# A change to a kernel

A Trainium2 kernel in raw Bass. Each change is traced through the code before it is run; then its result is given, and at the end why.

## The inputs

From the reference program:

~~~python
D_MODEL = 1024
BATCH = 1
SEQ = 256
DEPTH = 1
NORM_EPS = 1e-6
N_BRANCHES = 4
BRANCH_WIDTH = 512
D_FF = 4 * D_MODEL
Q_BLOCK = 128
DN_HEADS = 4
DN_HEAD_DIM = 128
DN_CONV = 4
DN_CHUNK = 64
MLA_HEADS = 4
MLA_Q_RANK = 256
MLA_KV_RANK = 128
MLA_NOPE = 128
MLA_ROPE = 64
MLA_V = 128
MLA_QK_DIM = MLA_NOPE + MLA_ROPE
ROPE_THETA = 10000.0
SG_GROUPS = 4
SG_GROUP_DIM = 128
SG_CHUNK = 128
FOX_HEADS = 4
FOX_HEAD_DIM = 128
IN_SPLITS = (
    3 * DN_HEADS * DN_HEAD_DIM,
    DN_HEADS * DN_HEAD_DIM,
    DN_HEADS,
    DN_HEADS,
    MLA_Q_RANK,
    MLA_KV_RANK,
    MLA_ROPE,
    SG_GROUPS * SG_GROUP_DIM,
    SG_GROUPS * SG_GROUP_DIM,
    3 * FOX_HEADS * FOX_HEAD_DIM,
    FOX_HEADS,
    N_BRANCHES * D_MODEL,
)
D_IN = sum(IN_SPLITS)
DEPTH_2 = 2
PLE_DIM = 256
N_EVEN = (DEPTH_2 + 1) // 2
N_ODD = DEPTH_2 // 2
SSD_HEADS = 16
SSD_HEAD_DIM = 64
SSD_INNER = SSD_HEADS * SSD_HEAD_DIM
SSD_GROUPS = 2
SSD_HPG = SSD_HEADS // SSD_GROUPS
SSD_STATE = 128
def setup_inputs(seed=0):
    out = dict(first_inputs(seed))
    for name, value in second_inputs(seed + 1).items():
        if name != "x":
            out[name + "_2"] = value
    return out
def setup_inputs(seed=0):
    import zlib
    import numpy as np
    out = dict(_drawn_inputs(seed))
    spreads = {}
    factors = {'mla_q_norm_g': 5.233,
     'mla_kv_norm_g': 3.37,
     'mla_qk_q_g': 5.053,
     'mla_qk_k_g': 5.242,
     'fox_q_norm_g': 4.035,
     'fox_k_norm_g': 4.323,
     'ssd_conv_b_2': 8.0,
     'ssd_d_2': 47.886,
     'ssd_norm_w_2': 200.0,
     'b_qkv_2': 8.0,
     'attn_sinks_2': 8.0,
     'b_o_2': 5.099,
     'b_ple_gate_2': 8.0,
     'dn_a_log': 32.6,
     'sg_v_norm_g': 3.476,
     'dn_dt_bias': 8.0,
     'dn_out_norm_g': 3.189}
    for name, (base, spread) in spreads.items():
        noise = np.random.default_rng([zlib.crc32(name.encode()), seed]).standard_normal(out[name].shape)
        drawn = base * np.exp(spread * noise) if base else spread * noise
        out[name] = jnp.asarray(drawn.astype(out[name].dtype))
    for name, factor in factors.items():
        out[name] = (out[name] * factor).astype(out[name].dtype)
    return out
~~~

## The kernel

This version passes the check below. Parts that the changes do not touch are left out, as marked.

~~~python
from contextlib import ExitStack
import numpy as np
import concourse.bass as bass
from concourse import mybir
F32 = mybir.dt.float32
F32R = mybir.dt.float32r
I32 = mybir.dt.int32
ACT = mybir.ActivationFunctionType
ALU = mybir.AluOpType
AX_X = mybir.AxisListType.X
P = 128
TOK = 256
NT = TOK // P
D = 1024
KD = D // P
BANK = 512
NEG = -1.0e30
DN_H = 4
DH = 128
W = 512
# ... lines 21 to 24 left out
(O_DN, O_Z, O_A, O_B, O_CQ, O_CKV, O_KR, O_SU, O_SV, O_FOX, O_FF, O_GATE) = (
    [sum(IN_SIZES[:i]) for i in range(len(IN_SIZES))])
ABC = O_SU - O_A
SSD_H, SSD_D, SSD_N, SSD_G = 16, 64, 128, 2
# ... lines 29 to 31 left out
PLE = 256
AH, AKV, AD = 16, 4, 64
# ... lines 34 to 39 stand in the diff
APART = 4
AHEAD = SPLIT - 1
# ... lines 42 to 48 stand in the diff
        g.append((n, "w_in", KD, O_DN + j * W, W, "F"))
    g.append(("abc", "w_in", KD, O_A, ABC + DN_H, "T"))
    g.append(("z", "w_in", KD, O_Z, W, "T"))
# ... lines 52 to 70 left out
    for c in range(2):
        g.append((f"wo{c}", "w_out", KD, c * W, W, "T"))
    for c in range(DFF // W):
        g.append((f"f1_{c}", "w_ff1", KD, c * W, W, "F"))
# ... lines 75 to 84 stand in the diff
    for part, k0 in (("a", KD), ("b", 0)):
        for c in range(2):
            g.append((f"mo{c}{part}", "w_out_mix", KD, c * W, W, "T", k0))
# ... lines 88 to 106 left out
    chunks, units, left = {}, [], [0, 0]
    for n, (name, w, kt, c0, width, mode, *k0) in enumerate(g):
        first, k0 = len(units), k0[0] if k0 else 0
# ... lines 110 to 113 left out
        chunks[name] = (n, first, len(units), kt, width, mode, left[n % 2])
# ... lines 115 to 118 left out
def turn_plan():
    plan, at = {}, 0
# ... lines 121 to 126 left out
def const_table():
    i = np.arange(P)
    same = (i[:, None] // 64) == (i[None, :] // 64)
    parts = {
        "eps6": np.full((P, 1), 1e-6),
        "eps5": np.full((P, 1), 1e-5),
# ... lines 133 to 139 stand in the diff
        "open": np.zeros((P, P)),
        "causal1": np.where(i[None, :] <= i[:, None], 0.0, NEG),
# ... lines 142 to 151 stand in the diff
        at += a.shape[1]
        cols.append(np.asarray(a, np.float32))
    return np.ascontiguousarray(np.concatenate(cols, axis=1))
# ... lines 155 to 161 left out
def starts(table):
    out, at = {}, 0
# ... lines 164 to 167 left out
def build(nc, a, out):
    chunks, units = gemm_plan()
# ... lines 170 to 173 left out
    C = CONST
    ctx = ExitStack()
    with ctx:
# ... lines 177 to 184 left out
        XThi = sb("XThi", [P, KD, TOK], F32R)
        XTlo = sb("XTlo", [P, KD, TOK], F32R)
# ... lines 187 to 194 left out
        logit = sb("logit", [P, NT, 16])
        sp_y = sb("sp_y", [P, NT, 16])
# ... lines 197 to 202 left out
        def con(name):
            at, n = C[name]
            return ct[:, at:at + n]
        ident = con("ident")
# ... lines 207 to 210 left out
        def headv(name):
            at = head_at[name]
            return heads[:, at:at + dict(HEADS)[name]]
# ... lines 214 to 235 left out
        gcs = sb("gcs", [P, 4, 4], where=m1)
# ... lines 237 to 251 left out
        dn = sb("dn", [P, 13, 1024], where=m1a)
# ... lines 253 to 284 left out
        PThi = sb("PThi", [P, 2, TOK], F32R)
        PTlo = sb("PTlo", [P, 2, TOK], F32R)
        dtv = sb("dtv", [P, NT, SSD_H])
        da = sb("da", [P, NT, SSD_H])
        ea2 = sb("ea2", [P, SSD_H])
# ... lines 290 to 305 left out
        zz = sb("zz", [P, NT, D], where=m3)
# ... lines 307 to 338 left out
        scale = dn[:, 9, 0:NT * P].rearrange("p (t s) -> p t s", t=NT)
        d_sq = dn[:, 7:9, :].rearrange("p a b -> p (a b)")
# ... lines 341 to 349 stand in the diff
        pm = ctx.enter_context(nc.psum_tensor("pm", [P, 4, BANK], F32))
        names = """p0_in f_rows x_in x1_in id_in r_in eye c_in k_in w_hi w_lo w_used evac0 evac1 t_pe t_hi t_lo rstd xn cols dn_sq
            dn_l2 dn_rn dn_qkn sp_in sp_e dn_g dn_gc dn_gcs dn_gex dn_rows dn_e0 dn_egr dn_e dn_kk dn_lt dn_kv
# ... lines 353 to 359 stand in the diff
        s_raw = [sem(f"s_raw{i}") for i in range(RAW)]
        evac = (S["evac0"], S["evac1"])
        def evac_at(name):
            return evac[chunks[name][0] % 2], chunks[name][6]
        arrived, per_slot = [], [0] * RAW
        for u, (w, k, nk, c0, width) in enumerate(units):
            per_slot[u % RAW] += len(pieces(c0, width))
            arrived.append(per_slot[u % RAW])
        def landed(name):
            return chunks[name][2]
        def begun(name, n):
            return chunks[name][1] + n
        def branch_tiles(i):
            at = 4 * (0, 0, 1, 1)[i]
            return slice(at, at + 4)
        def accT(name):
            n, _, _, _, w, _, _ = chunks[name]
            return acc[:, n % 2, :, 0:w]
# ... lines 378 to 385 left out
        def heads_tiles(br, st):
            at = branch_tiles((1, 3)[st // 2]).start + 2 * (st % 2)
            return br[:, at:at + 2, :].rearrange("p a b -> p (a b)")
        def score_side(st, i):
            at = 3 * P + 8 * i
# ... lines 391 to 396 stand in the diff
        @block.sync
        def _(sp_):
            sp_.dma_start(X[:, 0, :], a["x"][0:P, :]).then_inc(S["x_in"], 16)
            sp_.dma_start(X[:, 1, :], a["x"][P:2 * P, :]).then_inc(S["x1_in"], 16)
            for u, (w, k, nk, c0, width) in enumerate(units):
# ... lines 402 to 405 left out
                at = 0
                for col, n in pieces(c0, width):
                    src = a[w][k * P:(k + nk) * P, col:col + n].rearrange("(k p) n -> p k n", p=P)
                    sp_.dma_start(raw[:, u % RAW, 0:nk, at:at + n], src).then_inc(s_raw[u % RAW], 16)
# ... lines 410 to 413 left out
            for t in range(NT):
                sp_.wait_ge(S["x_end"], 4 + t)
                sp_.dma_start(rows_out[:, t, W:D], X[:, t, W:D]).then_inc(S["out_done"], 16)
            sp_.wait_ge(S["out_done"], 48)
        @block.gpsimd
        def _(pool):
            for u, (w, k, nk, c0, width) in enumerate(units):
                pool.wait_ge(S["w_hi"], u + 1)
                nc.gpsimd.tensor_tensor(wlo[:, u % SPLIT, 0:nk, 0:width], raw[:, u % RAW, 0:nk, 0:width],
                                        whi[:, u % SPLIT, 0:nk, 0:width].bitcast(F32),
                                        ALU.subtract).then_inc(S["w_lo"], 1)
        @block.scalar
        def _(act):
            seq = [0]
            def link(ins):
                seq[0] += 1
                ins.then_inc(S["act_seq"], 1)
                act.wait_ge(S["act_seq"], seq[0])
            def fn(out_, in_, func, **k):
                return nc.scalar.activation(out_, in_, func, **k)
            def logs():
                nc.scalar.preload_act_table_set("natural_log_exp_and_others")
            split = [0]
            def high_halves(until):
                while split[0] < min(until, len(units)):
                    u = split[0]
                    w, k, nk, c0, width = units[u]
                    act.wait_ge(s_raw[u % RAW], 16 * arrived[u])
                    if u >= SPLIT:
                        act.wait_ge(S["w_used"], u - SPLIT + 1)
                    fn(whi[:, u % SPLIT, 0:nk, 0:width], raw[:, u % RAW, 0:nk, 0:width],
                       ACT.Copy).then_inc(S["w_hi"], 1)
                    split[0] += 1
# ... lines 447 to 449 left out
            def leave(name, out_, func=ACT.Copy):
                ready(name)
                view = accF(name) if chunks[name][5] == "F" else accT(name)
                fn(out_, view, func).then_inc(evac_at(name)[0], 1)
            def turn(name, hi, gain=None, first=0, stop=None):
                g0, n, nf = turns[name]
                for g in range(first, n if stop is None else stop):
                    k = min(2, nf - 2 * g)
                    act.wait_ge(S["t_pe"], g0 + g + 1)
                    bank = pm[:, (g0 + g) % 4, 0:k * TOK].rearrange("p (f t) -> p f t", t=TOK)
                    if gain is None:
                        fn(hi[:, 2 * g:2 * g + k, :], bank, ACT.Copy).then_inc(S["t_hi"], 1)
                    else:
                        for f in range(k):
                            last = fn(hi[:, 2 * g + f, :], bank[:, f, :], ACT.Copy, scale=gain(2 * g + f))
                        last.then_inc(S["t_hi"], 1)
            def turn_tile(name, hi, t):
                g0 = turns[name][0]
                for h in range(2):
                    g = g0 + 2 * t + h
                    act.wait_ge(S["t_pe"], g + 1)
                    bank = pm[:, g % 4, :].rearrange("p (f t) -> p f t", t=P)
# ... lines 472 to 487 left out
            rstd(rs[:, 0:NT], ss[:, 0:NT], D, eps6).then_inc(S["rstd"], 1)
            act.wait_ge(S["cols"], 1)
            fn(colA[:], pm[:, 0, 0:n_a], ACT.Copy)
            fn(colB[:], pm[:, 0, P:P + n_b], ACT.Copy).then_inc(S["cols"], 1)
            act.wait_ge(S["cols"], 2)
# ... lines 493 to 512 left out
            fn(abc[:], accT("abc")[:, :, 0:ABC], ACT.Copy).then_inc(evac_at("abc")[0], 1)
# ... lines 514 to 527 left out
            logs()
            act.wait_ge(S["dn_gcs"], 1)
# ... lines 530 to 536 stand in the diff
            leave("fq", fx[:, :, 0:W])
            high_halves(begun("fk", 3) + AHEAD)
            leave("fk", fx[:, :, W:2 * W])
# ... lines 540 to 546 stand in the diff
            fn(merged[:], fx[:, :, 0:D], ACT.Square).then_inc(S["f_sq"], 1)
            act.wait_ge(S["dn_uw"], 1)
            fn(d_u, pm[:, 0:2, :].rearrange("p a b -> p (a b)"), ACT.Copy)
            fn(d_w, pm[:, 2:4, :].rearrange("p a b -> p (a b)"), ACT.Copy).then_inc(S["dn_uws"], 1)
            nc.scalar.preload_act_table_set("natural_log")
            act.wait_ge(S["f_ss"], 1)
            link(fn(rs1[:, 0:16], ss1[:, 0:16], ACT.Ln, scale=1.0 / DH, bias=eps6))
            logs()
            fn(rs1[:, 0:16], rs1[:, 0:16], ACT.Exp, scale=-0.5).then_inc(S["f_rn"], 1)
# ... lines 556 to 598 left out
            fn(BRhi[:, branch_tiles(2), :].rearrange("p a b -> p (a b)"),
               pm[:, 0:2, :].rearrange("p a b -> p (a b)"), ACT.Copy).then_inc(S["s_hi"], 1)
# ... lines 601 to 689 left out
            rstd(rs[:, 0:NT], ss[:, 0:NT], D, eps6).then_inc(S["rstd"], 1)
            high_halves(landed("f1_0") + AHEAD)
            act.wait_ge(S["r_row"], 1)
            fn(rb[:], pm[:, 0, 0:TOK], ACT.Copy).then_inc(S["r_rowc"], 1)
            for c in range(DFF // W):
                high_halves(landed(f"f1_{c}") + AHEAD)
                act.wait_ge(S["f1_r"], c + 1)
                if c >= 1:
                    act.wait_ge(S["f1_lo"], c)
                link(fn(f1s[:], f1r[:], ACT.Square))
                fn(FFhi[:, 4 * c:4 * c + 4, :], f1s[:], ACT.Copy).then_inc(S["f1_hi"], 1)
# ... lines 701 to 704 left out
            act.dma_start(pin[:], a["p0"].rearrange("(t p) d -> p t d", p=P)).then_inc(S["p_in"], 16)
            high_halves(landed("f2_1") + AHEAD)
            turn("x3", XThi, first=2)
            high_halves(landed("xbc1") + AHEAD)
# ... lines 709 to 730 stand in the diff
                act.wait_ge(S["b_yd"], b + 1)
                t, cols = b // 2, slice((b % 2) * W, (b % 2 + 1) * W)
                return fn((xe, hst)[t][:, cols], yd[:, t, cols], ACT.Square, accum_out=ss[:, b:b + 1])
            for hb in range(8):
                act.wait_ge(S["b_e0"], hb + 1)
# ... lines 736 to 743 stand in the diff
                if hb in (4, 6):
# ... lines 745 to 748 left out
            for c in range(2):
# ... lines 750 to 752 left out
                fn(BYhi[:, 8 + 4 * c:12 + 4 * c, :], accF(f"sb{c}"), ACT.Copy).then_inc(S["c_hi"], 1)
# ... lines 754 to 764 left out
            def feed_forward(i):
# ... lines 766 to 775 left out
                for c in range(-(-DFF2 // W)):
# ... lines 777 to 783 left out
                    fn(Hhi[:, 4 * c:4 * c + nf, :], fh[:, 0:nf, :], ACT.Copy).then_inc(S["h_hi"], 1)
# ... lines 785 to 861 left out
        def _(v):
            seq = [0]
            V = nc.vector
            def link(ins):
                seq[0] += 1
                ins.then_inc(S["dve_seq"], 1)
                v.wait_ge(S["dve_seq"], seq[0])
            def turn(name, hi, lo, gain=None, first=0, stop=None):
                g0, n, nf = turns[name]
                for g in range(first, n if stop is None else stop):
                    k = min(2, nf - 2 * g)
                    v.wait_ge(S["t_hi"], g0 + g + 1)
                    bank = pm[:, (g0 + g) % 4, 0:k * TOK].rearrange("p (f t) -> p f t", t=TOK)
                    if gain is None:
                        V.tensor_tensor(lo[:, 2 * g:2 * g + k, :], bank, hi[:, 2 * g:2 * g + k, :].bitcast(F32),
                                        ALU.subtract).then_inc(S["t_lo"], 1)
                    else:
                        for f in range(k):
                            last = V.scalar_tensor_tensor(
                                out=lo[:, 2 * g + f, :], in0=bank[:, f, :], scalar=gain(2 * g + f),
                                in1=hi[:, 2 * g + f, :].bitcast(F32), op0=ALU.mult, op1=ALU.subtract)
                        last.then_inc(S["t_lo"], 1)
# ... lines 884 to 911 left out
            def softplus_tail(x, y, n, bank, first=64, step=64):
                at = [bank[:, first + step * i:first + step * i + NT * n].rearrange("p (t h) -> p t h", t=NT) for i in range(3)]
                z, p, o = at[0:3]
                zs_, z2 = (b[:, :, 0:n] for b in (sp_z, sp_z2))
                link(V.tensor_scalar(z, y, 2.0, None, ALU.add))
                link(V.reciprocal(z, z))
                V.tensor_tensor(zs_, z, y, ALU.mult)
                link(V.tensor_tensor(p, z, y, ALU.mult))
                link(V.tensor_tensor(z2, p, zs_, ALU.mult))
                link(V.tensor_scalar(p, z2, 1.0 / 17, 1.0 / 15, ALU.mult, ALU.add))
                link(V.tensor_tensor(p, p, z2, ALU.mult))
                for k in (13, 11, 9, 7, 5, 3):
                    link(V.scalar_tensor_tensor(out=p, in0=p, scalar=1.0 / k, in1=z2, op0=ALU.add, op1=ALU.mult))
                V.tensor_scalar(sp[:, :, 0:n], x, 0.0, None, ALU.max)
                link(V.scalar_tensor_tensor(out=p, in0=p, scalar=1.0, in1=zs_, op0=ALU.add, op1=ALU.mult))
                link(V.scalar_tensor_tensor(out=o, in0=p, scalar=2.0, in1=sp[:, :, 0:n], op0=ALU.mult, op1=ALU.add))
                return o
# ... lines 929 to 948 left out
            for i, turn_at in ((0, 0.25), (1, 0.0)):
# ... lines 950 to 952 left out
                parts = (6.28125, 0.00193500518798828125, 2 * np.pi - 6.28125 - 0.00193500518798828125)
# ... lines 954 to 981 left out
            v.wait_ge(S["w_used"], landed("abc"))
# ... lines 983 to 997 left out
            softplus = softplus_tail(logit[:, :, 0:8], sp_y[:, :, 0:8], 8, free, 0, 16)
# ... lines 999 to 1007 left out
            V.tensor_tensor(kT, pm[:, 2:4, :].rearrange("p a b -> p (a b)"), kT, ALU.mult).then_inc(S["dn_qkn"], 1)
# ... lines 1009 to 1012 left out
            link(V.tensor_copy(gcs[:, 0:2, :], sums[:, 0:2, :]))
            V.tensor_tensor(gcs[:, 2:4, :], sums[:, 2:4, :], gcs[:, 0:2, :], ALU.subtract).then_inc(S["dn_gcs"], 1)
# ... lines 1015 to 1039 stand in the diff
            V.tensor_tensor(ht(d_kbe), kp, heads_of(gex[:, 2]), ALU.mult)
# ... lines 1041 to 1064 stand in the diff
                if s == 2:
                    v.wait_ge(*evac_at("z"))
                    V.tensor_tensor(zs[:].rearrange("p t (k s) -> p t k s", s=P),
# ... lines 1068 to 1076 stand in the diff
            u4 = d_u.rearrange("p (h t s) -> p h t s", h=4, t=NT)
            vn4 = d_vn.rearrange("p (h t s) -> p h t s", h=4, t=NT)
            for n in range(4):
                t, r = n // 2, 64 * (n % 2)
                if n == 0:
                    v.wait_ge(S["dn_uws"], 1)
# ... lines 1083 to 1089 left out
                if n == 0:
                    V.tensor_copy(d_s, pm[:, 3, :]).then_inc(S["sc_s"], 1)
                    v.wait_ge(S["f_rn"], 1)
                    V.tensor_tensor(fx[:, :, 0:D].rearrange("p t (k d) -> p t k d", d=DH),
                                    fx[:, :, 0:D].rearrange("p t (k d) -> p t k d", d=DH),
                                    rs1[:, 0:16].rearrange("p (t k) -> p t k", t=NT).unsqueeze(3)
                                    .to_broadcast([P, NT, 8, DH]), ALU.mult).then_inc(S["f_xn"], 1)
# ... lines 1097 to 1139 left out
            for g in range(4):
                half = pm[:, g // 2, (g % 2) * TOK:(g % 2 + 1) * TOK].rearrange("p (n t) -> p n t", n=NT)
# ... lines 1142 to 1235 left out
            def added(name, c):
                v.wait_ge(S["w_used"], landed(name))
                x = X[:, :, c * W:(c + 1) * W]
                V.tensor_tensor(x, accT(name), x, ALU.add).then_inc(evac_at(name)[0], 1)
# ... lines 1240 to 1248 left out
            for c in range(DFF // W):
                v.wait_ge(S["w_used"], landed(f"f1_{c}"))
                if c >= 1:
                    v.wait_ge(S["f1_hi"], c)
# ... lines 1253 to 1256 left out
                V.engine_nop().then_inc(S["f1_r"], 1)
                v.wait_ge(S["f1_hi"], c + 1)
                V.tensor_tensor(FFlo[:, 4 * c:4 * c + 4, :], f1s[:], FFhi[:, 4 * c:4 * c + 4, :].bitcast(F32),
                                ALU.subtract).then_inc(S["f1_lo"], 1)
# ... lines 1261 to 1268 left out
            for j in range(3):
                v.wait_ge(S["w_used"], landed(f"xbc{j}"))
# ... lines 1271 to 1278 left out
                    if back < 3:
                        link(last)
# ... lines 1281 to 1304 stand in the diff
            v.wait_ge(S["s_cb"], 1)
            V.tensor_tensor(cbm[:], pm[:, 0, :].rearrange("p (k s) -> p k s", s=P),
                            con("tri").unsqueeze(1).to_broadcast([P, 4, P]), ALU.mult)
            v.wait_ge(S["s_ac"], 1)
            sums = pm[:, 2, 0:3 * SSD_H].rearrange("p (k h) -> p k h", k=3)
            link(V.tensor_copy(acs[:, 0:2, :], sums[:, 0:2, :]))
            V.tensor_tensor(acs[:, 2, :], sums[:, 2, :], acs[:, 0, :], ALU.subtract).then_inc(S["s_acc"], 1)
# ... lines 1312 to 1318 left out
            def short_input(c):
                v.wait_ge(S["w_used"], landed(f"sh{c}"))
# ... lines 1321 to 1335 left out
            def short_output(c):
                v.wait_ge(S["w_used"], landed(f"sb{c}"))
# ... lines 1338 to 1359 left out
                                       op0=ALU.min, op1=ALU.mult).then_inc(S["b_m"], 1)
            def finished(b):
# ... lines 1362 to 1368 stand in the diff
            decays(1)
            for hb in range(8):
# ... lines 1371 to 1400 left out
            def normed(n, at, turned, t):
# ... lines 1402 to 1411 left out
                for c in range(2):
                    cols = slice(c * W, (c + 1) * W)
# ... lines 1414 to 1437 left out
            def feed_forward(i):
# ... lines 1439 to 1453 left out
                def gate(part, c, t, whole=True):
                    cols = slice(c * W, (c + 1) * W)
# ... lines 1456 to 1524 left out
        def _(pe):
            T = nc.tensor
            def turn(name, src, first=0, stop=None):
                g0, n, nf = turns[name]
                for g in range(first, n if stop is None else stop):
                    if g0 + g >= 4:
                        pe.wait_ge(S["t_lo"], g0 + g - 3)
                    for f in range(min(2, nf - 2 * g)):
                        for t in range(NT):
                            k = 2 * g + f
                            last = T.transpose(pm[:, (g0 + g) % 4, f * TOK + t * P:f * TOK + (t + 1) * P],
                                               src[:, t, k * P:(k + 1) * P], ident)
                    last.then_inc(S["t_pe"], 1)
# ... lines 1538 to 1563 left out
            def tiles_apart(name, hi, lo, half, between=None, apart=APART):
                n, first, end, kt, width, mode, left = chunks[name]
# ... lines 1566 to 1578 left out
            def product(name, hi, lo, start=0, stop=None, ready=None):
                n, first, end, kt, width, mode, left = chunks[name]
# ... lines 1581 to 1609 left out
            def mm(o, lhs, rhs, start=True, stop=True, **k):
                return T.matmul(o, lhs, rhs, start=start, stop=stop, **k)
            def flat(i, n=P):
                return pm[:, i // BANK, i % BANK:i % BANK + n]
# ... lines 1614 to 1617 left out
            T.transpose(pm[:, 0, P:P + n_b], rowsB[0:n_b, :], ident[0:n_b, 0:n_b]).then_inc(S["cols"], 1)
            pe.wait_ge(S["x1_in"], 16)
            pe.wait_ge(S["cols"], 2)
# ... lines 1621 to 1635 left out
            def from_x(name, start=0, stop=None):
                product(name, XThi, XTlo, start, stop)
# ... lines 1638 to 1649 left out
            mm(pm[:, 0, 20:24], con("tri"), nlf[:, 1, :], start=False).then_inc(S["dn_gc"], 1)
# ... lines 1651 to 1661 left out
            pe.wait_ge(S["dn_e0"], 1)
            pe.wait_ge(S["dn_egr"], 1)
# ... lines 1664 to 1671 stand in the diff
            for i in range(0, 1024, P):
                T.transpose(flat(i), kT[:, i:i + P], ident)
                last = T.transpose(flat(2 * BANK + i), d_v[:, i:i + P], ident)
            last.then_inc(S["dn_kv"], 1)
            from_x("fk", 3, 4)
# ... lines 1677 to 1687 stand in the diff
                for hf in range(2):
                    if s == 1:
# ... lines 1690 to 1712 stand in the diff
            for n in range(4):
                t, r = n // 2, 64 * (n % 2)
                rows = slice(r, r + 64)
                def tile(h):
                    return (h * NT + t) * P
                o_bank = pm[rows, 1 + t, :]
                if n:
# ... lines 1720 to 1725 left out
                    for h in range(4):
                        mm(o_bank[:, h * P:(h + 1) * P], qT[:, tile(h) + r:tile(h) + r + 64],
                           d_s[:, h * P:(h + 1) * P], start=h == 0, stop=False, skip_group_check=True)
# ... lines 1729 to 1735 stand in the diff
                last.then_inc(S["sc_su"], 1)
                from_x(*(("su", 1, 2), ("su", 3, 4), ("gate0_0", 1, 2), ("gate0_0", 3, 4))[n])
# ... lines 1738 to 1743 left out
            def half(name, hi, lo, u, i):
                n, first, _, kt, width, mode, _ = chunks[name]
# ... lines 1746 to 1749 left out
                at, k = (first + u) % SPLIT, UK * u + i
# ... lines 1751 to 1767 left out
                if i == 1:
                    last.then_inc(S["w_used"], 1)
# ... lines 1770 to 1909 left out
            product("xbc0", XThi, XTlo, 1, ready=turned("x3"))
# ... lines 1911 to 1926 stand in the diff
                for g in range(2):
# ... lines 1928 to 1930 left out
            last.then_inc(S["s_cb"], 1)
            for g in range(2):
                last = T.transpose(pm[:, 1, g * P:(g + 1) * P], xbcT[:, 8 + g, 0:P], ident)
            last.then_inc(S["s_bt"], 1)
# ... lines 1935 to 1947 stand in the diff
            last.then_inc(S["s_yo"], 1)
            def rows(hb):
# ... lines 1950 to 1958 left out
            def heads_out(hb):
                b, half = hb // 2, hb % 2
# ... lines 1961 to 1963 left out
                for r in range(4):
                    at = (4 * half + r) * SSD_D
# ... lines 1966 to 1983 stand in the diff
            from_x("sh1")
            from_x("sb1")
# ... lines 1986 to 2019 left out
            pe.wait_ge(S["p_in"], 32)
# ... lines 2021 to 2109 left out
    def flat(name, *shape):
        return np.ascontiguousarray(inputs[name]).reshape(shape)
# ... lines 2112 to 2145 left out
~~~

## The check

Each version is built for the chip and then run in the instruction-level simulator with its race detector on. The run must end, and the outputs must be finite and agree with the reference within bounds. A version can fail by a data race, a semaphore race, a deadlock, NaN or inf, wrong values, a read of memory that it has not written, or a refusal by the build. The simulator fills memory that was never written with NaN and refuses most reads of bytes that still belong to an earlier tile.

## Change 1, to the kernel above

~~~diff
--- before.py
+++ after.py
@@ -34,6 +34,7 @@
 M_XBC, M_DT, M_B = D, D + XBC, D + XBC + SSD_H
 M_C, M_H = M_B + D, M_B + 2 * D
 ALPHA = 4 ** 0.25
+ZA, ZB = 336, 344
 UK = 2
 RAW = 5
 SPLIT = 6
@@ -42,7 +43,11 @@
 PARTIAL = ("mo0a", "mo1a", "ao0a", "ao1a", "ao0b", "ao1b")
 CONTINUED = ("mo0b", "mo1b", "ao0b", "ao1b", "ao0c", "ao1c")
 def pieces(c0, width):
-    return ((c0, ABC), (O_FF, DN_H)) if width == ABC + DN_H else ((c0, width),)
+    if width == ABC + DN_H:
+        return (c0, ABC), (O_FF, DN_H)
+    if width == SSD_H + ZA:
+        return (c0, SSD_H), (0, ZA)
+    return ((c0, width),)
 def gemm_plan():
     g = []
     for j, n in enumerate(("dq", "dk", "dv")):
@@ -75,10 +80,11 @@
     for c in range(2):
         g.append((f"f2_{c}", "w_ff2", DFF // P, c * W, W, "T"))
     for c in range(3):
+        if c == 2:
+            g.append(("dt", "w_in_mix", KD, M_DT, SSD_H + ZA, "T"))
         g.append((f"xbc{c}", "w_in_mix", KD, M_XBC + c * W, W, "F"))
-    g.append(("dt", "w_in_mix", KD, M_DT, SSD_H, "T"))
     for c in range(2):
-        g.append((f"mz{c}", "w_in_mix", KD, c * W, W, "T"))
+        g.append((f"mz{c}", "w_in_mix", KD, ZA + c * ZB, ZB, "T"))
     for c in range(2):
         for n, o in (("sc", M_C), ("sh", M_H), ("sb", M_B)):
             g.append((f"{n}{c}", "w_in_mix", KD, o + c * W, W, "F"))
@@ -133,7 +139,7 @@
         "freq": np.broadcast_to(
             (np.float32(10000.0) ** (-np.arange(0, ROPE, 2, dtype=np.float32) / ROPE))[None], (P, ROPE // 2)),
         "ident": np.eye(P),
-        "tri64": (i[:, None] <= i[None, :]) & same, "strict64": (i[:, None] < i[None, :]) & same,
+        "tri64": (i[:, None] <= i[None, :]) & same,
         "blk64": same, "tri": i[:, None] <= i[None, :], "ones": np.ones((P, P)),
         "strict": i[:, None] < i[None, :],
         "causal0": np.where(i[None, :] <= i[:, None], 0.0, NEG),
@@ -142,10 +148,12 @@
         "prev": np.where(i[None, :] > i[:, None], 0.0, NEG),
         "causal2": np.where(i[None, :] <= i[:, None], 0.0, NEG),
     }
+    r, c = i[:, None] % 64, i[None, :64]
+    parts["tri64c"] = r <= c
+    parts["identc"] = r == c
     for s in range(6):
         h = 1 << s
-        parts[f"lvl{s}"] = ((i[:, None] // (2 * h) == i[None, :] // (2 * h))
-                            & ((i[:, None] // h) % 2 == 0) & ((i[None, :] // h) % 2 == 1))
+        parts[f"lvl{s}"] = (r // (2 * h) == c // (2 * h)) & ((r // h) % 2 == 0) & ((c // h) % 2 == 1)
     at, cols = 0, []
     for n, a in parts.items():
         CONST[n] = (at, a.shape[1])
@@ -341,9 +349,10 @@
         qT, kT = dn[:, 4, :], dn[:, 5, :]
         qT4, kT4, vT4 = (dn[:, 4 + i, :].rearrange("p (h t) -> p h t", h=4) for i in range(3))
         d_v = dn[:, 6, :]
-        d_e, d_lt, d_at, d_egr, d_br = dn[:, 2, :], dn[:, 1, :], dn[:, 3, :], dn[:, 9, :], dn[:, 0, :]
+        d_e, d_lt, d_at, d_br = (dn[:, i, 0:W] for i in (2, 1, 3, 0))
+        d_egr = dn[:, 9, :]
         d_kbe, d_kdec, d_vb = dn[:, 7, :], dn[:, 8, :], dn[:, 0, :]
-        d_x, d_y, d_t1, d_mls = dn[:, 10, :], dn[:, 11, :], dn[:, 12, :], (dn[:, 6, :], dn[:, 2, :])
+        d_x, d_y, d_t1, d_mls = dn[:, 10, 0:W], dn[:, 11, 0:W], dn[:, 12, 0:W], (dn[:, 6, 0:W], dn[:, 2, 0:W])
         d_u, d_w, d_vn, d_s, d_o, d_osq = (
             dn[:, 6, :], dn[:, 12, :], dn[:, 1, :], dn[:, 10, 0:W], dn[:, 5, :], dn[:, 2, :])
         acc = ctx.enter_context(nc.psum_tensor("acc", [P, 2, NT, BANK], F32))
@@ -353,7 +362,7 @@
             dn_vb dn_y1 dn_ml dn_xn dn_zg dn_t1 dn_t1c dn_pq dn_y dn_uw dn_uws sc_ws sc_vn sc_su sc_s dn_osq dn_oss dn_orn dn_o
             m_cn m_cn2 m_in m_sqs m_ss m_rn m_ang m_cs m_rope m_tn m_tnc m_tr m_trc a_sc a_s a_e a_p a_pt a_ptc
             a_o a_hi a_lo f_sq f_ss f_rn f_xn f_t f_tc f_cum f_d s_sq s_ss s_rn s_v s_w s_wt s_mx s_m s_hi s_lo
-            g_done f1_r f1_hi f1_lo silu2 p_in dt_in dt_e dt_g s_cb s_xs s_xsc s_xd s_bt s_btc s_ac
+            g_done f1_r f1_hi f1_lo silu2 p_in dt_in dt_e dt_done s_cb s_xs s_xsc s_xd s_bt s_btc s_ac
             s_acc s_eac s_xe s_st s_stc s_yo s_yod b_row b_e0 b_e b_m b_y b_yd y_z y_ss y_n c_out c_hi c_lo
             ln_in ln_sum ln_rs xh h_x h_hi h_lo a_kd g_x g_s x_end r_row r_rowc t_half q_in act_seq dve_seq fin out_done""".split()
         S = {n: sem(n) for n in names}
@@ -391,6 +400,12 @@
             return pm[:, 2 * (st % 2), at:at + 4].rearrange("p (h j) -> p h j", h=2)
         FILLED = [begun("aq1", 1), begun("aq1", 2), begun("ao0a", 0), begun("ao1a", 0), begun("ao0b", 0),
                   begun("ao1b", 0), begun("ao0c", 0), begun("ao0c", 1)]
+        def diag(j):
+            return slice(64 * j, 64 * j + 64)
+        def own(first, j):
+            return pm[diag(j), first:first + 2, :].rearrange("p a (k s) -> p (a k) s", s=P)[:, :, diag(j)]
+        def by_tile(ap):
+            return ap.rearrange("p (k s) -> p k s", s=64)
         def level_end(s):
             return begun("fv", s + 2) if s < 3 else begun("sv", s - 2)
         block = ctx.enter_context(nc.Block())
@@ -530,7 +545,8 @@
             fn(gex[:, 0:2, :, :], gcs[:].rearrange("p (k t) h -> p k t h", k=2), ACT.Exp).then_inc(S["dn_gex"], 1)
             act.wait_ge(S["dn_rows"], 1)
             act.wait_ge(S["dn_qkn"], 1)
-            fn(d_br, pm[:, 2:4, :].rearrange("p a b -> p (a b)"), ACT.Copy)
+            for j in range(2):
+                fn(by_tile(d_br[diag(j)]), own(2, j), ACT.Copy)
             act.wait_ge(S["dn_e0"], 1)
             fn(d_e, d_e, ACT.Exp).then_inc(S["dn_e"], 1)
             fn(d_egr, pm[:, 0:2, :].rearrange("p a b -> p (a b)"), ACT.Exp).then_inc(S["dn_egr"], 1)
@@ -540,7 +556,8 @@
             for s in range(6):
                 for hf in range(2):
                     act.wait_ge(S["dn_t1"], 2 * s + hf + 1)
-                    fn((d_t1 if s else d_x)[:, hf * W:(hf + 1) * W], pm[:, 2 * hf, :], ACT.Copy).then_inc(S["dn_t1c"], 1)
+                    cols = slice(hf * TOK, (hf + 1) * TOK)
+                    fn((d_t1 if s else d_x)[:, cols], pm[:, 2 * hf, 0:TOK], ACT.Copy).then_inc(S["dn_t1c"], 1)
                 high_halves(level_end(s) + AHEAD)
                 if s == 3:
                     leave("fv", fx[:, :, 2 * W:3 * W])
@@ -709,22 +726,28 @@
             def silu2(j):
                 act.wait_ge(*evac_at(f"xbc{j}"))
                 fn(xbcT[:, 4 * j:4 * j + 4, :], xbcT[:, 4 * j:4 * j + 4, :], ACT.Silu).then_inc(S["silu2"], 1)
-            for j in range(3):
-                silu2(j)
-                if j == 0:
-                    turn("p0", PThi)
-                if j < 2:
-                    high_halves(landed(("xbc1", "xbc2")[j]) + AHEAD)
+            silu2(0)
+            turn("p0", PThi)
+            high_halves(landed("xbc1") + AHEAD)
+            silu2(1)
+            high_halves(landed("dt") + AHEAD)
             logs()
             fn(ea2[:], headv("ssd_a_log"), ACT.Exp)
             act.wait_ge(S["dt_in"], 1)
             fn(sp_y[:], sp_y[:], ACT.Exp, scale=-1.0).then_inc(S["dt_e"], 1)
-            high_halves(begun("mz0", 2) + AHEAD)
+            high_halves(begun("xbc2", 2) + AHEAD)
+            act.wait_ge(S["dt_done"], 1)
+            fn(zz[:, :, 0:ZA], accT("dt")[:, :, SSD_H:], ACT.Silu).then_inc(evac_at("dt")[0], 1)
+            high_halves(landed("xbc2") + AHEAD)
+            silu2(2)
+            leave("mz0", zz[:, :, ZA:ZA + ZB], ACT.Silu)
+            logs()
+            high_halves(begun("mz1", 1) + AHEAD)
             act.wait_ge(S["s_bt"], 1)
             fn(bmt[:], pm[:, 1, 0:2 * P], ACT.Copy).then_inc(S["s_btc"], 1)
             act.wait_ge(S["s_acc"], 1)
             fn(eac[:], acs[:, 1:3, :], ACT.Exp).then_inc(S["s_eac"], 1)
-            high_halves(begun("mz1", 1) + AHEAD)
+            high_halves(begun("mz1", 3) + AHEAD)
             act.wait_ge(S["s_st"], 1)
             fn(hst[:], pm[:, 2:4, :].rearrange("p a b -> p (a b)"), ACT.Copy).then_inc(S["s_stc"], 1)
             def squares(b):
@@ -736,8 +759,7 @@
                 row = pm[:, row_bank(hb), :]
                 fn(row, row, ACT.Exp).then_inc(S["b_e"], 1)
                 if hb == 1:
-                    leave("mz0", zz[:, :, 0:W], ACT.Silu)
-                    leave("mz1", zz[:, :, W:D], ACT.Silu)
+                    leave("mz1", zz[:, :, ZA + ZB:D], ACT.Silu)
                     logs()
                 if hb in (1, 4, 7):
                     high_halves(begun("sc0", (1, 4, 7).index(hb)) + AHEAD)
@@ -1015,25 +1037,24 @@
             v.wait_ge(S["dn_rows"], 1)
             for h in range(4):
                 for t in range(NT):
-                    i = (h * NT + t) * P
-                    last = V.scalar_tensor_tensor(out=d_e[:, i:i + P], in0=pm[:, i // BANK, i % BANK:i % BANK + P],
-                                                  scalar=gcs[:, t, h:h + 1], in1=con("strict64"),
-                                                  op0=ALU.subtract, op1=ALU.mult)
+                    i = h * NT + t
+                    for j in range(2):
+                        last = V.tensor_scalar(d_e[diag(j), 64 * i:64 * i + 64], own(0, j)[:, i, :],
+                                               gcs[diag(j), t, h:h + 1], 0.0, ALU.subtract, ALU.min)
             last.then_inc(S["dn_e0"], 1)
             v.wait_ge(S["dn_gex"], 1)
             V.tensor_tensor(gex[:, 2], beta[:], gex[:, 0], ALU.mult)
             v.wait_ge(S["dn_kk"], 1)
             v.wait_ge(S["dn_e"], 1)
-            V.scalar_tensor_tensor(out=pm[:, 0:2, :].rearrange("p a b -> p (a b)"), in0=d_e, scalar=1.0,
-                                   in1=pm[:, 0:2, :].rearrange("p a b -> p (a b)"), op0=ALU.min, op1=ALU.mult)
-            V.scalar_tensor_tensor(out=pm[:, 2:4, :].rearrange("p a b -> p (a b)"), in0=d_e, scalar=1.0, in1=pm[:, 2:4, :].rearrange("p a b -> p (a b)"),
-                                   op0=ALU.min, op1=ALU.mult).then_inc(S["dn_lt"], 1)
+            for i in range(2):
+                last = V.scalar_tensor_tensor(out=pm[:, i, :], in0=d_e, scalar=1.0, in1=pm[:, i, :],
+                                              op0=ALU.min, op1=ALU.mult)
+            last.then_inc(S["dn_lt"], 1)
             v.wait_ge(S["dn_lt"], 1)
             v.wait_ge(S["dn_egr"], 1)
-            V.tensor_tensor(d_lt, pm[:, 0:2, :].rearrange("p a b -> p (a b)"), d_br, ALU.mult)
-            V.tensor_tensor(d_at.rearrange("p (k s) -> p k s", s=P),
-                            pm[:, 2:4, :].rearrange("p a (k s) -> p (a k) s", s=P),
-                            con("tri64").unsqueeze(1).to_broadcast([P, 8, P]), ALU.mult).then_inc(S["dn_lt"], 1)
+            V.tensor_tensor(d_lt, pm[:, 0, :], d_br, ALU.mult)
+            V.tensor_tensor(by_tile(d_at), by_tile(pm[:, 1, :]), con("tri64c").unsqueeze(1).to_broadcast([P, 8, 64]),
+                            ALU.mult).then_inc(S["dn_lt"], 1)
             v.wait_ge(S["dn_kv"], 1)
             kp = ht(pm[:, 0:2, :].rearrange("p a b -> p (a b)"))
             vp = ht(pm[:, 2:4, :].rearrange("p a b -> p (a b)"))
@@ -1041,24 +1062,23 @@
             V.tensor_tensor(ht(d_kdec), kp, heads_of(gex[:, 1]), ALU.mult)
             V.tensor_tensor(ht(d_vb), vp, heads_of(beta[:]), ALU.mult).then_inc(S["dn_vb"], 1)
             def level_mask(s):
-                V.tensor_tensor(d_mls[s % 2].rearrange("p (k s) -> p k s", s=P),
-                                d_lt.rearrange("p (k s) -> p k s", s=P),
-                                con(f"lvl{s}").unsqueeze(1).to_broadcast([P, 8, P]), ALU.mult).then_inc(S["dn_ml"], 1)
+                V.tensor_tensor(by_tile(d_mls[s % 2]), by_tile(d_lt),
+                                con(f"lvl{s}").unsqueeze(1).to_broadcast([P, 8, 64]), ALU.mult).then_inc(S["dn_ml"], 1)
             level_mask(0)
             v.wait_ge(S["dn_ml"], 1)
-            V.tensor_tensor(d_y.rearrange("p (k s) -> p k s", s=P), ident.unsqueeze(1).to_broadcast([P, 8, P]),
-                            d_mls[0].rearrange("p (k s) -> p k s", s=P), ALU.subtract).then_inc(S["dn_y1"], 1)
+            V.tensor_tensor(by_tile(d_y), con("identc").unsqueeze(1).to_broadcast([P, 8, 64]), by_tile(d_mls[0]),
+                            ALU.subtract).then_inc(S["dn_y1"], 1)
             level_mask(1)
             v.wait_ge(S["dn_y1"], 1)
             level_mask(2)
             V.tensor_tensor(qT, qT, d_egr, ALU.mult).then_inc(S["dn_y"], 1)
             for s in range(2, 6):
                 for hf in range(2):
-                    half = slice(hf * W, (hf + 1) * W)
+                    half = slice(hf * TOK, (hf + 1) * TOK)
                     v.wait_ge(S["dn_pq"], 2 * (s - 2) + hf + 1)
-                    V.tensor_tensor(d_x[:, half], d_x[:, half], pm[:, 2 * hf + 1, :], ALU.subtract)\
+                    V.tensor_tensor(d_x[:, half], d_x[:, half], pm[:, 2 * hf + 1, 0:TOK], ALU.subtract)\
                         .then_inc(S["dn_xn"], 1)
-                    V.tensor_tensor(d_y[:, half], d_y[:, half], pm[:, 2 * hf, :], ALU.subtract)\
+                    V.tensor_tensor(d_y[:, half], d_y[:, half], pm[:, 2 * hf, 0:TOK], ALU.subtract)\
                         .then_inc(S["dn_xn"], 1)
                 if s < 5:
                     level_mask(s + 1)
@@ -1068,9 +1088,9 @@
                                     zs[:].rearrange("p t (k s) -> p t k s", s=P),
                                     o_g[:].unsqueeze(1).unsqueeze(1).to_broadcast([P, NT, 4, P]), ALU.mult)
             for hf in range(2):
-                half = slice(hf * W, (hf + 1) * W)
+                half = slice(hf * TOK, (hf + 1) * TOK)
                 v.wait_ge(S["dn_pq"], 8 + hf + 1)
-                V.tensor_tensor(d_y[:, half], d_y[:, half], pm[:, 2 * hf, :], ALU.subtract).then_inc(S["dn_y"], 1)
+                V.tensor_tensor(d_y[:, half], d_y[:, half], pm[:, 2 * hf, 0:TOK], ALU.subtract).then_inc(S["dn_y"], 1)
             v.wait_ge(S["f_sq"], 1)
             V.tensor_reduce(ss1[:, 0:16], merged[:].rearrange("p t (k d) -> p (t k) d", d=DH), AX_X, ALU.add)\
                 .then_inc(S["f_ss"], 1)
@@ -1281,24 +1301,26 @@
                 last.then_inc(evac_at(f"xbc{j}")[0], 1)
                 if j == 1:
                     turn("p0", PThi, PTlo)
+                    v.wait_ge(S["w_used"], landed("dt"))
+                    gd = accT("dt")[:, :, 0:SSD_H]
+                    link(V.tensor_tensor(gd, gd, headv("ssd_dt_bias").unsqueeze(1).to_broadcast([P, NT, SSD_H]),
+                                         ALU.add))
+                    link(V.tensor_copy(logit[:], gd))
+                    V.scalar_tensor_tensor(out=sp_y[:], in0=gd, scalar=-1.0, in1=logit[:], op0=ALU.mult,
+                                           op1=ALU.max).then_inc(S["dt_in"], 1)
                     v.wait_ge(S["s_xs"], 1)
                     for t in range(NT):
                         V.tensor_tensor(by_head(yd[:, t, :]),
                                         by_head(pm[:, 2 * t:2 * t + 2, :].rearrange("p a b -> p (a b)")),
                                         per_head(headv("ssd_d")), ALU.mult)
-            v.wait_ge(S["w_used"], landed("dt"))
-            gd = accT("dt")
-            link(V.tensor_tensor(gd, gd, headv("ssd_dt_bias").unsqueeze(1).to_broadcast([P, NT, SSD_H]), ALU.add))
-            link(V.tensor_copy(logit[:], gd))
-            V.scalar_tensor_tensor(out=sp_y[:], in0=gd, scalar=-1.0, in1=logit[:], op0=ALU.mult,
-                                   op1=ALU.max).then_inc(S["dt_in"], 1)
-            v.wait_ge(S["dt_e"], 1)
-            softplus = softplus_tail(logit[:], sp_y[:], SSD_H, acc[:, chunks["dt"][0] % 2, 0, :])
-            V.tensor_copy(dtv[:], softplus)
-            V.scalar_tensor_tensor(out=da[:], in0=softplus, scalar=-1.0,
-                                   in1=ea2[:].unsqueeze(1).to_broadcast([P, NT, SSD_H]),
-                                   op0=ALU.mult, op1=ALU.mult).then_inc(evac_at("dt")[0], 1)
-            v.wait_ge(*evac_at("dt"))
+                    v.wait_ge(S["dt_e"], 1)
+                    softplus = softplus_tail(logit[:], sp_y[:], SSD_H,
+                                             acc[:, chunks["dt"][0] % 2, 0, SSD_H + ZA:BANK], 0, 32)
+                    V.tensor_copy(dtv[:], softplus)
+                    V.scalar_tensor_tensor(out=da[:], in0=softplus, scalar=-1.0,
+                                           in1=ea2[:].unsqueeze(1).to_broadcast([P, NT, SSD_H]),
+                                           op0=ALU.mult, op1=ALU.mult).then_inc(S["dt_done"], 1)
+            v.wait_ge(S["dt_done"], 1)
             for t in range(NT):
                 x = by_head(pm[:, 2 * t:2 * t + 2, :].rearrange("p a b -> p (a b)"))
                 V.tensor_tensor(by_head(xdt[:, t, :]), x, per_head(dtv[:, t, :]), ALU.mult).then_inc(S["s_xd"], 1)
@@ -1362,7 +1384,9 @@
                 y = yd[:, b // 2, (b % 2) * W:(b % 2 + 1) * W]
                 v.wait_ge(S["b_y"], 2 * b + 2)
                 link(V.tensor_tensor(pm[:, 2, :], pm[:, 2, :], y, ALU.add))
-                v.wait_ge(*evac_at(f"mz{b % 2}"))
+                v.wait_ge(*evac_at("dt"))
+                for c in range(2):
+                    v.wait_ge(*evac_at(f"mz{c}"))
                 V.tensor_tensor(y, pm[:, 2, :], zz[:, b // 2, (b % 2) * W:(b % 2 + 1) * W], ALU.mult)\
                     .then_inc(S["b_yd"], 1)
             decays(0)
@@ -1664,8 +1688,10 @@
             for h in range(4):
                 for t in range(NT):
                     i = (h * NT + t) * P
-                    mm(flat(i), kT[:, i:i + P], kT[:, i:i + P])
-                    last = mm(flat(2 * BANK + i), kT[:, i:i + P], qT[:, i:i + P])
+                    for j in range(2):
+                        at, cols = i // 2, slice(i + 64 * j, i + 64 * j + 64)
+                        mm(pm[diag(j), 0, at:at + 64], kT[:, cols], kT[:, cols])
+                        last = mm(pm[diag(j), 1, at:at + 64], kT[:, cols], qT[:, cols])
             last.then_inc(S["dn_kk"], 1)
             from_x("fk", 1, 3)
             pe.wait_ge(S["dn_lt"], 2)
@@ -1677,11 +1703,15 @@
             from_x("fv", 0, 1)
             pe.wait_ge(S["dn_vb"], 1)
             pe.wait_ge(S["dn_y1"], 1)
+            def blocks(hf, bank, lhs, rhs):
+                for k in range(4):
+                    for j in range(2):
+                        at = slice(hf * TOK + 64 * k, hf * TOK + 64 * k + 64)
+                        moving = ident[diag(j), diag(j)] if rhs is None else rhs[diag(j), at]
+                        last = mm(pm[diag(j), 2 * hf + bank, 64 * k:64 * k + 64], lhs[diag(j), at], moving)
+                return last
             for hf in range(2):
-                for j in range(4):
-                    i = hf * W + j * P
-                    last = T.transpose(pm[:, 2 * hf, j * P:(j + 1) * P], d_y[:, i:i + P], ident)
-                last.then_inc(S["dn_t1"], 1)
+                blocks(hf, 0, d_y, None).then_inc(S["dn_t1"], 1)
             from_x("fv", 1, 2)
             for s in range(1, 6):
                 pe.wait_ge(S["dn_ml"], s + 1)
@@ -1690,23 +1720,22 @@
                         pe.wait_ge(S["dn_t1c"], hf + 1)
                     else:
                         pe.wait_ge(S["dn_xn"], 4 * (s - 2) + 2 * hf + 2)
-                    for j in range(4):
-                        i = hf * W + j * P
-                        last = mm(pm[:, 2 * hf, j * P:(j + 1) * P], d_mls[s % 2][:, i:i + P], d_x[:, i:i + P])
-                    last.then_inc(S["dn_t1"], 1)
+                    blocks(hf, 0, d_mls[s % 2], d_x).then_inc(S["dn_t1"], 1)
                 for hf in range(2):
                     pe.wait_ge(S["dn_t1c"], 2 * s + hf + 1)
-                    for j in range(4):
-                        i = hf * W + j * P
-                        if s < 5:
-                            mm(pm[:, 2 * hf + 1, j * P:(j + 1) * P], d_y[:, i:i + P], d_t1[:, i:i + P])
-                        last = mm(pm[:, 2 * hf, j * P:(j + 1) * P], d_t1[:, i:i + P], d_y[:, i:i + P])
-                    last.then_inc(S["dn_pq"], 1)
+                    if s < 5:
+                        blocks(hf, 1, d_y, d_t1)
+                    blocks(hf, 0, d_t1, d_y).then_inc(S["dn_pq"], 1)
                 from_x(*(("fv", s + 1, s + 2) if s < 3 else ("sv", s - 3, s - 2)))
             pe.wait_ge(S["dn_y"], 3)
-            for i in range(0, 1024, P):
-                mm(flat(i), d_y[:, i:i + P], d_vb[:, i:i + P])
-                last = mm(flat(2 * BANK + i), d_kbe[:, i:i + P], d_y[:, i:i + P])
+            for i in range(8):
+                at, cols = slice(64 * i, 64 * i + 64), slice(P * i, P * i + P)
+                for j in range(2):
+                    mm(flat(P * i)[diag(j)], d_y[diag(j), at], d_vb[diag(j), cols])
+            for i in range(4):
+                for k, j in ((i, 0), (i + 4, 1), (i + 4, 0), (i, 1)):
+                    last = mm(flat(2 * BANK + P * k + 64 * j, 64), d_kbe[diag(j), P * k:P * k + P],
+                              d_y[diag(j), 64 * k:64 * k + 64])
             last.then_inc(S["dn_uw"], 1)
             from_x("sv", 3, 4)
             from_x("su", 0, 1)
@@ -1729,7 +1758,7 @@
                 pe.wait_ge(S["sc_vn"], n + 1)
                 for h in range(4):
                     i = tile(h)
-                    last = mm(o_bank[:, h * P:(h + 1) * P], d_at[rows, i + r:i + r + 64], d_vn[rows, i:i + P],
+                    last = mm(o_bank[:, h * P:(h + 1) * P], d_at[rows, i // 2:i // 2 + 64], d_vn[rows, i:i + P],
                               start=n == 0 and h == 0, stop=True, skip_group_check=True)
                     if n < 3:
                         last = mm(pm[:, 3, h * P:(h + 1) * P], d_kdec[rows, i:i + P], d_vn[rows, i:i + P])
@@ -1911,16 +1940,17 @@
             product("xbc1", XThi, XTlo)
             pe.wait_ge(S["p_in"], 16)
             turn("p0", pin)
-            product("xbc2", XThi, XTlo, 0, 3)
+            product("dt", XThi, XTlo)
+            product("xbc2", XThi, XTlo, 0, 1)
             pe.wait_ge(S["silu2"], 2)
             pe.wait_ge(*turned("p0")(0))
             for t in range(NT):
                 for f in range(8):
                     last = T.transpose(flat(t * D + f * P), xbcT[:, f, t * P:(t + 1) * P], ident)
             last.then_inc(S["s_xs"], 1)
-            product("xbc2", XThi, XTlo, 3, 4)
-            product("dt", XThi, XTlo)
-            from_x("mz0", 0, 2)
+            product("xbc2", XThi, XTlo, 1, 4)
+            from_x("mz0")
+            from_x("mz1", 0, 1)
             pe.wait_ge(S["s_xd"], 2)
             pe.wait_ge(S["silu2"], 3)
             for c in range(2):
@@ -1935,13 +1965,13 @@
             for c in range(2):
                 mm(pm[:, 2, c * SSD_H:(c + 1) * SSD_H], con("tri"), da[:, c, :])
             mm(pm[:, 2, 2 * SSD_H:3 * SSD_H], ones, da[:, 0, :]).then_inc(S["s_ac"], 1)
-            from_x("mz0", 2, 4)
+            from_x("mz1", 1, 3)
             pe.wait_ge(S["s_btc"], 1)
             pe.wait_ge(S["s_xe"], 1)
             for g in range(2):
                 last = mm(pm[:, 2 + g, :], bmt[:, g * P:(g + 1) * P], xe[:, g * W:(g + 1) * W])
             last.then_inc(S["s_st"], 1)
-            from_x("mz1", 0, 1)
+            from_x("mz1", 3, 4)
             pe.wait_ge(S["s_stc"], 1)
             for g in range(2):
                 last = mm(pm[:, 2 + g, :], xbcT[:, 10 + g, P:2 * P], hst[:, g * W:(g + 1) * W])
@@ -1966,18 +1996,16 @@
                     x = (b % 2) * W + at
                     last = mm(pm[:, 2, at:at + SSD_D], em[:, hb % 4, r, :], xdt[:, b // 2, x:x + SSD_D])
                 last.then_inc(S["b_y"], 1)
-            from_x("mz1", 1, 2)
             rows(0)
             rows(1)
-            from_x("mz1", 2, 4)
+            from_x("sc0", 0, 1)
             rows(2)
             for hb in range(8):
                 if hb in (0, 3, 6):
-                    from_x("sc0", hb // 3, hb // 3 + 1)
+                    from_x("sc0", hb // 3 + 1, hb // 3 + 2)
                 heads_out(hb)
                 if hb < 5:
                     rows(hb + 3)
-            from_x("sc0", 3, 4)
             from_x("sh0")
             from_x("sb0")
             from_x("sc1")
~~~

### Trace

1. Hunks in order.
- Constants `ZA, ZB = 336, 344`; `pieces` gains a two-piece case for width 352.
- Plan: "dt" moves before "xbc2" and widens to 352; mz0/mz1 become 344 wide from column 336.
- Const table: drops "strict64"; "tri64c", "identc" and lvl0-5 are 64 wide.
- Views d_e, d_lt, d_at, d_br, d_x, d_y, d_t1 and d_mls shrink to 0:W.
- Semaphore dt_g becomes dt_done; helpers diag, own, by_tile.
- ACT: d_br copies, t1 copies, the order of silu2/dt/mz0/mz1.
- DVE: d_e, dn_lt, level masks, Y/X updates, the dt block moved into j == 1, `finished` waits.
- PE: kk, `blocks`, u/w products, d_at columns, order of xbc/dt/mz/sc0.

2. Column cover of the z gate. dt takes weight columns M_DT..+16 into local 0:16 and 0:336 into 16:352. mz0 takes 336:680, mz1 680:1024. The writes are `zz[:, :, 0:ZA]` from `accT("dt")[:, :, SSD_H:]` (336 wide), then 336:680 and 680:1024 (344 each). The cover is exact. Two DMAs per dt unit count twice through `per_slot[...] += len(pieces(...))`, so `16 * arrived[u]` matches. The other special width is 456+4=460, distinct from 352. Whether some left-out chunk is 352 wide is not visible.

3. Accumulator slots. Call xbc0's slot p. Then xbc1 is 1-p, dt p, xbc2 1-p, mz0 p, mz1 1-p, sc0 p. Evacuations on p: DVE (xbc0), ACT (dt), ACT (mz0); on 1-p: DVE (xbc1), DVE (xbc2), ACT (mz1). Each chunk still increments once, in plan order, so thresholds keep one meaning, subject to the `product` wait in left-out lines.

4. Does the dt scratch fit and stay private? `acc[:, slot, 0, SSD_H + ZA:BANK]` is 160 columns; first=0, step=32, NT*n=32 gives 0:32, 32:64, 64:96. Matmuls write 0:352, so no overlap. ACT's Silu reads the same bank, but behind `act.wait_ge(S["dt_done"], 1)`, raised by the da instruction that ends the DVE work. z is written before it is read; each DVE instruction has at most one PSUM tensor input (y, zs_, z2 and sp sit in SBUF).

5. Can the new order deadlock? Let x = first unit of xbc2. ACT's `high_halves(landed("dt") + AHEAD)` reaches x+4 and needs w_used up to x-1: dt alone. DVE then sees dt land, raises dt_in; ACT raises dt_e. `begun("xbc2", 2) + AHEAD` has last u = x+6, needing w_used x+1: xbc2 unit 0, which PE does before its silu2 wait. silu2(1) precedes that on ACT, so PE reaches s_xs; DVE passes s_xs, dt_e, dt_done. ACT writes zz, raises dt's evacuation, then `landed("xbc2") + AHEAD` has last u = x+8, needing x+3: units 0-2, whose high halves exist. DVE evacuates xbc2, silu2(2) passes. PE's mz0 needs dt's evacuation, already given.

6. Continuing: at that point w_hi covers mz0 and mz1 unit 0, just what PE runs before its s_xd wait. `begun("mz1", 1) + AHEAD`: last u is mz1+5, needs all of mz0. s_bt then s_btc. PE's `from_x("mz1", 1, 3)` has its halves. `begun("mz1", 3) + AHEAD`: last u is mz1+7, needs mz1 units 0 and 1, available. That gives sc0 units 0-3, so sc0 at the rows and at hb 0, 3, 6 never starves. sc0 starts on p after mz0's evacuation, done long before. `leave("mz1")` at hb 1 stays where the old leaves stood, so `finished(0)` waits on the same ACT point as before. No cycle appears.

7. zz is written earlier than before. Its region `where=m3` is laid out in omitted lines; whether another tenant lives between dt_done and hb 1 cannot be read. Earlier PE readers are behind dt's w_used in PE order.

8. d_e. `own(0, j)[:, i, :]` for i=0, j=0: partitions 0:64, columns 0:64; i=5, j=1: bank 1, 64:128, columns 192:256; i=7, j=1: bank 1, columns 448:512. Index i = h*NT+t is the old layout. min(row-gcs, 0) then Exp equals the old value on the upper triangle and gives 1 elsewhere, later masked by lvl or tri64c. Pointer scalar gcs starts on the same partitions. All 8*64 columns and both halves are written before Exp reads.

9. kk and lt. PE writes `pm[diag(j), 0, at:at + 64]`, at = 64*(h*2+t), 0..448: both banks full. M=64 outputs at partition 0 or 64 select column tiles; the tensor-engine page of the Trainium skill ties the column tile to the output's start partition, at 0/32/64/96. Banks 0-1 are free since dn_egr and dn_e0 were awaited. DVE multiplies each by d_e with one PSUM input, waits dn_lt 1 and dn_egr, writes d_lt and d_at. d_br was written by two ACT copies ahead of dn_egr. dn_lt still totals 2.

10. `blocks`: hf=0,k=0,j=0 uses d_y[0:64, 0:64]; k=3,j=1 uses [64:128, 192:256]; hf=1 shifts by 256 and goes to bank 2. Identity operand `ident[diag(j), diag(j)]` shares the row base. s=0 fills d_x for both halves via t1c cols 0:256 and 256:512. Counts: dn_t1 12, dn_pq 10, dn_xn 4 per level, dn_y 3, unchanged. Block-diagonal algebra is preserved: 64-blocks never coupled under the old same-block masks. d_at is read at `i // 2`, matching 64*(h*NT+t).

11. Row tiles sharing a bank. Diagonal blocks write partitions 0:64 and 64:128, different quadrants; the PSUM page measures collisions per bank and quadrant. The w loop is sharper: order (i,0),(i+4,1),(i+4,0),(i,1) gives row0/bank2, row64/bank3, row0/bank3, row64/bank2, all with 128 output partitions. The middle pair touches one bank and all quadrants from different row tiles, consecutively, with nothing between. On silicon that page warns of a collision. The first and second, and third and fourth, are in different banks. Whether the simulator counts PE-against-PE in one queue is not shown; the matmuls start and complete in program order, by the tensor-engine page, and addresses are disjoint (P*k+64*j). This is possible, not certain.

12. u/w shapes: u is [64,128] at partitions diag(j); w is [128,64] at column 128k+64j, filling banks 2-3. All columns are written before dn_uw. Each matmul starts and stops alone, so cleared bits lose nothing. K=64 at partition 64 is legal by start partition. Aliases: d_vb over d_br after its read; d_mls[0] over d_v behind dn_kv; d_s over d_x behind dn_uws; d_w over d_t1 behind dn_uw.

13. Removed names strict64 and dt_g have no printed remaining use. Constants shrink by 384 columns.

14. Weighing: the riskiest new access is the bank-sharing of the row tiles in the w loop, then the earlier zz write. The latter is gated by `act.wait_ge(S["dt_done"], 1)`, the former rests on disjoint addresses and PE order. No certain fault is met; a pass is expected, with a PSUM bank conflict as the main alternative.

Verdict before the run: it passes the check (chance of passing: 71 in 100).

### Result

The version failed with a data race.

~~~text
PsumBankConflict: PSUM bank conflict (core 0): PE WRITE(pm) and the earlier PE WRITE(pm) both use PSUM bank 7, partitions 0-31, and nothing orders them: the earlier instruction is PE instruction #920 and engine PE is only synchronized with PE instructions through #890. PSUM collision: two Tensor Engine matmuls from different row tiles (stationary operands at SBUF partitions 64 and 0, tiling mode 64x128) write the same PSUM bank quadrant (partitions 0-127 and 0-127) without ordering. The PE array runs different row tiles of one tiling mode concurrently; on trn2 this is NRT error 1004 (PSUM_COLLISION) at 4 or more fp32 columns per matmul and silently wrong sums at 1-2 columns.
Prior Instruction I-6030 :  PE Matmult out=[dt.float32@pm_set+1600:[[2048, 128], [1, 64]]] in=[dt.float32@dn_set+863488:[[13312, 64], [1, 64]], dt.float32@dn_set+859648:[[13312, 64], [1, 128]]] start_tensor_calc=True stop_tensor_calc=True tile_size=(64, 128) tile_position=(64, 0) 
Current Instruction I-6031 :  PE Matmult out=[dt.float32@pm_set+1536:[[2048, 128], [1, 64]]] in=[dt.float32@dn_set+11520:[[13312, 64], [1, 64]], dt.float32@dn_set+7680:[[13312, 64], [1, 128]]] start_tensor_calc=True stop_tensor_calc=True tile_size=(64, 128) tile_position=(0, 0) 
~~~

## Trying a fix

Step 11 found it: I-6030 is (i+4, 1) at i = 0, pm column 1600; I-6031 is (i+4, 0), column 1536. Both lie in `pm` bank 3, the message's bank 7. As long as both write this bank, row tiles 64 and 0 need a wait or an explicit drain between them; disjoint addresses do not help.

~~~diff
--- before.py
+++ after.py
@@ -563,5 +563,5 @@
                     leave("fv", fx[:, :, 2 * W:3 * W])
             fn(merged[:], fx[:, :, 0:D], ACT.Square).then_inc(S["f_sq"], 1)
-            act.wait_ge(S["dn_uw"], 1)
+            act.wait_ge(S["dn_uw"], 2)
             fn(d_u, pm[:, 0:2, :].rearrange("p a b -> p (a b)"), ACT.Copy)
             fn(d_w, pm[:, 2:4, :].rearrange("p a b -> p (a b)"), ACT.Copy).then_inc(S["dn_uws"], 1)
@@ -1733,9 +1733,12 @@
                 for j in range(2):
                     mm(flat(P * i)[diag(j)], d_y[diag(j), at], d_vb[diag(j), cols])
-            for i in range(4):
-                for k, j in ((i, 0), (i + 4, 1), (i + 4, 0), (i, 1)):
-                    last = mm(flat(2 * BANK + P * k + 64 * j, 64), d_kbe[diag(j), P * k:P * k + P],
-                              d_y[diag(j), 64 * k:64 * k + 64])
-            last.then_inc(S["dn_uw"], 1)
+            for swap in range(2):
+                if swap:
+                    pe.wait_ge(S["dn_uw"], 1)
+                for i in range(4):
+                    for k, j in ((i + 4 * swap, 0), (i + 4 - 4 * swap, 1)):
+                        last = mm(flat(2 * BANK + P * k + 64 * j, 64), d_kbe[diag(j), P * k:P * k + P],
+                                  d_y[diag(j), 64 * k:64 * k + 64])
+                last.then_inc(S["dn_uw"], 1)
             from_x("sv", 3, 4)
             from_x("su", 0, 1)
~~~

Each pass gives row tile 0 one bank and row tile 64 the other; the PE wait on `dn_uw` separates the passes before the banks swap. All 16 products remain. ACT now waits for both increments, so it copies complete results. A left-out waiter on `dn_uw` is a small risk. The larger one is a later fault, such as the earlier write of `zz`, hidden by this stop; a pass is favoured. Chance of passing: 78 in 100.

The patched version passed the check.

The run confirms that the regrouping, with the wait between the two passes, clears the reported conflict and that the second `dn_uw` increment still ends in correct outputs; the patched version was not run on a chip. The patch cures the fault: within a pass each bank has one row tile, across its four trips too. It gives up only the overlap between the passes. The compact layout stays.

## Why change 1 failed

The deciding rule is in the PSUM page of the Trainium skill and in the message: different row tiles of one tiling mode may not write one bank and quadrant at the same time, even at disjoint columns. The array runs them concurrently, so queue order does not separate them. Before the change these products used full 128-row operands, hence one row tile. The fault is not the simulator's alone: the page measures error 1004 from 4 fp32 columns up, and these have 64.

The trace in hindsight. Step 11 marked the pair "possible, not certain" because matmuls complete in program order and "addresses are disjoint". Neither helps. The tensor-engine page has row tiles overlapping, starting about 4 ns apart, and the PSUM page guards by bank and quadrant rather than address. Step 14 repeated the error: "the former rests on disjoint addresses and PE order".

Step 11 also stopped at one trip. The last product of i = 0, (0, 1), is row tile 64 in `pm[:, 2]`, and the first of i = 1, (1, 0), is row tile 0 in `pm[:, 2]`: another adjacent pair of the same kind, not reported because the run had stopped. The wait in the patched version orders that kind too.

The earlier zz write that steps 7 and 14 held open is in the patched version as well, and no fault was reported there.

To carry over. When a matmul is split along its contraction into row tiles, list the bank and quadrants of all products that no wait separates, neighbours or not, across loop trips too. Two different row tiles of one tiling mode in one bank and quadrant need ordering beyond their place in the queue, even at disjoint columns.
